# A change to a kernel

A Trainium2 kernel in Tile. Each change is traced through the code before it is run; then its result is given, and at the end why.

## The inputs

From the reference program:

~~~python
D_MODEL = 2048
BATCH = 1
SEQ = 256
DEPTH = 1
CHUNK = 64
N_META = 16
Q_BLOCK = 128
EPS = 1e-6
D_SSM = D_MODEL // 2
SSM_GROUP = 16
N_SSM_GROUPS = D_SSM // SSM_GROUP
SSM_STATE = 64
DT_MIN = 1e-3
DT_MAX = 1e-1
MLA_HEADS = 8
QK_NOPE = 128
QK_ROPE = 64
V_HEAD = 128
Q_LORA = 512
KV_LORA = 256
D_ATTN = MLA_HEADS * V_HEAD
ROPE_BASE = 10000.0
D_MIX = D_SSM + D_ATTN
D_IN = D_SSM + Q_LORA + KV_LORA + QK_ROPE
D_FF = 5504
CONV_W = 3
_first_inputs = first_inputs
_narrow_inputs = first_inputs
DEPTH_2 = 2
HEAD_DIM = 128
N_MIXERS = 4
HEADS_PER_MIXER = D_MODEL // HEAD_DIM // N_MIXERS
GROUP_WIDTH = HEADS_PER_MIXER * HEAD_DIM
MIX_WIDTH = N_MIXERS * GROUP_WIDTH
ROPE_THETA = 500000.0
ROPE_FRACTION = 4
NSA_KV_WIDTH = HEAD_DIM
NSA_CMP_BLOCK = 32
NSA_CMP_STRIDE = 16
NSA_CMP_HIDDEN = 256
NSA_SLC_BLOCK = 64
NSA_TOPK = 16
NSA_LOCAL_BLOCKS = 2
NSA_WINDOW = 512
DIFF_QK_DIM = HEAD_DIM // 2
D_FF_2 = 5632
CONV_WIDTH = 3
NEG_INF = -1e30
FORCE_SCORE = 1e9
def setup_inputs(seed=0):
    out = dict(first_inputs(seed))
    for name, value in second_inputs(seed + 1).items():
        if name != "x":
            out[name + "_2"] = value
    return out
def setup_inputs(seed=0):
    import zlib
    import numpy as np
    out = dict(_drawn_inputs(seed))
    spreads = {}
    factors = {'lam_re': 3.229,
     'norm_mix_pre_2': 8.0,
     'norm_mix_post_2': 8.0,
     'norm_mlp_pre_2': 8.0,
     'norm_mlp_post_2': 8.0,
     'nsa_pe_k_2': 8.0,
     'nsa_pe_v_2': 8.0,
     'nsa_cmp_k1_2': 8.0,
     'nsa_cmp_k2_2': 8.0,
     'nsa_cmp_v1_2': 8.0,
     'nsa_cmp_v2_2': 7.11,
     'fox_forget_bias_2': 8.0,
     'diff_lambda_2': 8.0,
     'diff_norm_2': 64.0,
     'mlp_conv_b_2': 28.234}
    for name, (base, spread) in spreads.items():
        noise = np.random.default_rng([zlib.crc32(name.encode()), seed]).standard_normal(out[name].shape)
        drawn = base * np.exp(spread * noise) if base else spread * noise
        out[name] = jnp.asarray(drawn.astype(out[name].dtype))
    for name, factor in factors.items():
        out[name] = (out[name] * factor).astype(out[name].dtype)
    return out
~~~

## The kernel

This version passes the check below. Parts that the changes do not touch are left out, as marked.

~~~python
import math
from collections import deque
from contextlib import ExitStack
import numpy as np
import concourse.bass as bass
import concourse.tile as tile
from concourse import mybir
import concourse._compat as _compat
def _quiet(msg, *args, **kwargs):
    kwargs.pop("level", None)
_compat.warn_once_per_call_stack = _quiet
_compat.log.warn_once_per_call_stack = _quiet
# ... lines 13 to 15 left out
OP = mybir.AluOpType
AX = mybir.AxisListType
PSUM = bass.MemoryType.PSUM
# ... lines 19 to 21 left out
L = 272
LQ = 258
S = 256
# ... lines 25 to 32 left out
def _stream1(i):
# ... lines 34 to 54 left out
    for g in range(2):
        for h in range(2):
            out.append(_blk(w, range(4 * h, 4 * h + 4), _tiles(*range(4 * g, 4 * g + 4))))
    for t in range(0, 16, 2):
        out.append(_blk(wo, range(8), _tiles(t, t + 1)))
    w = i["w_up"][0]
    for t in range(NP1):
        for h in range(2):
            out.append(_blk(w, range(8 * h, 8 * h + 8), _tiles(t, NP1 + t)))
    out += _down(i["w_down"][0], NP1)
    return np.ascontiguousarray(np.stack(out), dtype=np.float32)
def _down(w, n):
    out = [w[k * 128:(k + 1) * 128] for k in range(n - 4)]
    for j in range(4):
        out.append(_blk(w, range(n - 4, n), np.arange(j * 512, j * 512 + 512)))
    return out
A_SEQ = [0, 3, 1, 2]
def _stream2(i, l):
    out = []
    w = i["w_in_2"][l]
    ar = np.arange
    def group(cols):
        for h in range(4):
# ... lines 78 to 80 left out
            out.append(u)
# ... lines 82 to 88 left out
    for m in A_SEQ:
        for g in (0, 1):
            out.append(_blk(w, range(4 * m, 4 * m + 4), ar(512 * g, 512 * g + 512)))
    for m in A_SEQ:
        out.append(_blk(w, range(4 * m, 4 * m + 4), ar(1024, 1536)))
    for p in (12, 14):
        for h in range(2):
            out.append(_blk(w, range(8 * h, 8 * h + 8), _tiles(p, p + 1)))
    w = i["mlp_w_up_2"][l]
    for t in range(0, NP2, 2):
        cols = _tiles(t, NP2 + t, t + 1, NP2 + t + 1)
        for h in range(4):
            out.append(_blk(w, range(4 * h, 4 * h + 4), cols))
    out += _down(i["mlp_w_down_2"][l], NP2)
    return np.ascontiguousarray(np.stack(out), dtype=np.float32)
def _cols(v):
    return np.ascontiguousarray(np.asarray(v, np.float32).reshape(-1, 128).T)
def _tables(pos, half, theta_pow, rows):
# ... lines 107 to 109 left out
    return np.cos(ang).T.astype(f), np.sin(ang).T.astype(f)
def _consts1():
    f = np.float32
    inv = (1.0 / (10000.0 ** (np.arange(0, 64, 2, dtype=f) / f(64)))).astype(f)
    ang = np.arange(L, dtype=f)[:, None] * inv[None, :]
    cos, sin = np.cos(ang).T, np.sin(ang).T
    C = np.concatenate([cos] * 4, 0)
    Sn = np.concatenate([sin] * 4, 0)
    R = np.zeros((128, 128), f)
    for b in (0, 64):
        for a in range(32):
            R[b + a, b + a + 32] = -1
            R[b + a + 32, b + a] = 1
    kp = np.arange(L)
    cid = np.where(kp < 16, 0, 1 + (kp - 16) // 64)
    q = np.arange(128)
    mA = np.where(cid[None, :144] <= (1 + q // 64)[:, None], 0, NEG)
    mB = np.where(cid[None, :] <= (3 + q // 64)[:, None], 0, NEG)
# ... lines 128 to 134 stand in the diff
    f = np.float32
    k = np.arange(128)
    q = np.arange(128)
    parts = []
    diag = np.where(k[None, :] <= q[:, None], 0, NEG)
    parts += [("M", np.concatenate([np.zeros((128, 128)), diag], 1))]
    sd = (k[:, None] < q[None, :]).astype(f)
    parts += [("T01", np.concatenate([sd, np.ones((128, 128)), sd], 1))]
    p = []
    for t in range(2):
        nk = 128 * (t + 1)
        kk = nk - 1 - np.arange(nk)
        p.append((kk[None, :] < (128 * t + q)[:, None] - 1).astype(f))
# ... lines 148 to 150 left out
    for g in range(4):
        for r in range(4):
            sel[32 * g + np.arange(15), 32 * r + np.arange(15)] = 1
# ... lines 154 to 156 left out
    for t in range(2):
        ok = (16 * np.arange(15) + 31)[None, :] <= (128 * t + q)[:, None]
# ... lines 159 to 162 left out
    pos = np.arange(S, dtype=f)
    for name, rot, blocks in (("A", 32, (0,)), ("D", 16, (0, 64))):
        half = rot // 2
        inv = (f(500000.0) ** (-np.arange(0, rot, 2, dtype=f) / f(rot))).astype(f)
        ang = pos[:, None] * inv[None, :]
        C = np.ones((128, S), f)
        Sn = np.zeros((128, S), f)
        R = np.zeros((128, 128), f)
        for b in blocks:
            for a in range(half):
                for o in (0, half):
                    C[b + o + a] = np.cos(ang[:, a])
# ... lines 175 to 177 left out
        parts += [("cos" + name, C), ("sin" + name, Sn), ("R" + name, R.T)]
    at, off = {}, 0
    for n, a in parts:
        at[n] = (off, off + a.shape[1])
        off += a.shape[1]
    return np.ascontiguousarray(np.concatenate([a for _, a in parts], 1), dtype=f), at
_C2, C2 = _consts2()
def layout(i):
    i = {k: np.asarray(v) for k, v in i.items()}
    f = np.float32
    A = {}
    h = np.concatenate([i["meta_tokens"], i["x"][0]], 0).T
# ... lines 190 to 199 left out
    A["s5"] = np.concatenate([
        i["lam_re"][0].reshape(32, 128).T, i["lam_im"][0].reshape(32, 128).T,
        np.repeat(i["log_dt"][0].reshape(32, 2).T, 64, axis=0)], 1).astype(f)
    bc = np.zeros((4, 32, 2, 64, 2, 16), f)
    for n, name in enumerate(("b_re", "b_im")):
        b = i[name][0].reshape(32, 2, 64, 16)
        for g in range(2):
            bc[n, :, g, :, g, :] = b[:, g]
    for n, name in enumerate(("c_re", "c_im")):
# ... lines 209 to 211 left out
    bc = bc.reshape(4, 8, 4, 128, 32).transpose(1, 3, 0, 2, 4)
# ... lines 213 to 215 left out
        g2.append(np.concatenate([_cols(i[n][l]) for n in (
            "norm_mix_pre_2", "norm_mix_post_2", "norm_mlp_pre_2", "norm_mlp_post_2", "diff_norm_2")], 1))
# ... lines 218 to 233 left out
        self.k, self.eng, self.fixed, self.per = k, eng, fixed, per
        self.clk = 0.0
# ... lines 236 to 247 left out
class Kern:
    NRAW = 5
    NQ = 8
    def __init__(self, ctx, tc, A, out, parts, taps):
        self.ctx, self.tc, self.nc, self.A, self.out, self.taps = ctx, tc, tc.nc, A, out, taps or {}
# ... lines 253 to 255 left out
        self.V = _Engine(self, nc.vector, 70.0, 1.04)
        self.G = _Engine(self, nc.gpsimd, 130.0, 2.15)
        self.H = _Engine(self, nc.scalar, 170.0, 0.72)
# ... lines 259 to 262 left out
        per = A["w2"].shape[0] // 2
# ... lines 264 to 281 left out
        self.small = self.pool("small", 4)
        pp = self.pool("ps", 1, space=PSUM)
        self.P2 = [pp.tile([128, 2, 512], F32, name="ps%d" % b) for b in range(4)]
        self.B = [self.P2[b // 2][:, b % 2] for b in range(8)]
    def pool(self, name, bufs=1, st=None, **kw):
        return (st or self.ctx).enter_context(self.tc.tile_pool(name=name, bufs=bufs, reuse_waits="tile", **kw))
    def slot(self, name, c, dt=F32R):
        pool = self.xp if name[0] == "x" else self.yp
        return pool.tile([128, L], dt, name="%s%d" % (name, c))
# ... lines 291 to 312 left out
    def side(self, gen):
        s = _Side(gen)
        self.sides.append(s)
        return s
# ... lines 317 to 321 left out
    def after(self, *engines, extra=150):
        return max([e.clk for e in engines]) + extra - self.t
    def mm(self, out, lhsT, rhs, start=True, stop=True, n=None, **kw):
        n = n or out.shape[-1]
        c = max(107.0, n / 2.4) * (4 if lhsT.dtype == F32 else 1)
        self.t += c
        self.nc.tensor.matmul(out, lhsT, rhs, start=start, stop=stop, skip_group_check=True, **kw)
    def tr(self, out, in_):
        k = in_.shape[0]
        self.t += 109.0
        self.nc.tensor.transpose(out, in_, self.ident[:k, :k])
# ... lines 333 to 341 left out
    def split(self):
# ... lines 343 to 350 left out
        src = r[:, j * f:(j + 1) * f]
        self.H.activation(h[:, :f], src, AF.Copy)
        self.V.clk = max(self.V.clk, self.H.clk)
# ... lines 354 to 363 left out
        h, l, at = self.ready.popleft()
# ... lines 365 to 370 left out
        nc.tensor.matmul(acc, wh, xh, start=start, stop=False, skip_group_check=True)
        nc.tensor.matmul(acc, wl, xh, start=False, stop=False, skip_group_check=True)
        nc.tensor.matmul(acc, wh, xl, start=False, stop=stop, skip_group_check=True)
# ... lines 374 to 378 left out
        acc = self.acc4(b, n)
# ... lines 380 to 403 left out
    def m2(self, b, xh, xl, f, pre=None):
        acc = [self.B[b + t][:, :f] for t in range(2)]
        for k in range(16):
            h, l = self.next()
            for t in range(2):
                ts = slice(t * 128, t * 128 + 128)
# ... lines 410 to 412 left out
    def split_act(self, hi, lo, src, gain):
        if gain is None:
            self.H.activation(hi, src, AF.Copy)
            self.V.tensor_tensor(lo, src, hi.bitcast(F32), OP.subtract)
        else:
            self.H.activation(hi, src, AF.Copy, scale=gain)
            self.V.scalar_tensor_tensor(lo, src, gain, hi.bitcast(F32), OP.mult, OP.subtract)
    def square(self, acc, src, first, eng=None):
        if first:
            self.H.activation(acc, src, AF.Square)
        else:
            n = acc.shape[-1]
            sq = self.work.tile([128, L], F32, name="sq")
            self.H.activation(sq[:, :n], src, AF.Square)
            (eng or self.G).tensor_tensor(acc, acc, sq[:, :n], OP.add)
    def stats(self, acc, n, nfeat, bank, rB, r_tok=None):
        nt = -(-n // 128)
        r = r_tok if r_tok is not None else self.small.tile([128, 4], F32, name="rtok")
        ms = self.small.tile([128, 4], F32, name="ms")
        w = [min(128, n - 128 * t) for t in range(nt)]
        for t in range(nt):
            self.mm(bank[:w[t], t:t + 1], acc[:, 128 * t:128 * t + w[t]], self.ones[:, 0:1])
        full = sum(x == 128 for x in w)
        spans = [(128, 0, full)] + ([(w[-1], full, full + 1)] if full < nt else [])
        for p, a, b in spans:
            self.V.tensor_scalar(ms[:p, a:b], bank[:p, a:b], 1.0 / nfeat, EPS, OP.mult, OP.add)
            self.G.tensor_tensor(r[:p, a:b], ms[:p, a:b], self.mhalf[:p, a:b], OP.pow)
        yield 1900
        for t in range(nt):
            self.tr(bank[:, 64 + 128 * t:64 + 128 * t + w[t]], r[:w[t], t:t + 1].to_broadcast([w[t], 128]))
        self.H.activation(rB[:, :n], bank[:, 64:64 + n], AF.Copy)
# ... lines 444 to 453 left out
    def block1(self):
        nc, A = self.nc, self.A
        V, G, H = self.V, self.G, self.H
# ... lines 457 to 465 left out
        gn = dict(mix=g[:, 0:16], ffn=g[:, 16:32], fin=g[:, 32:48], qa=g[:, 48:52], kva=g[:, 52:54],
                  ossm=g[:, 54:62], oattn=g[:, 62:70], dsk=g[:, 70:78], bglu=g[:, 78:86])
        nc.gpsimd.dma_start(self.ident, A["ident"])
        mx = ExitStack()
        self.yp = self.pool("y1", 1, mx)
        yh, yl = [None] * 16, [None] * 16
        sp = self.pool("s1", 1, mx)
        sp2 = self.pool("s1b", 2, mx)
        s5p = sp.tile([128, 96], F32, name="s5p")
        nc.gpsimd.dma_start(s5p, A["s5"])
        c1 = sp.tile([128, 1488], F32, name="c1")
# ... lines 477 to 483 stand in the diff
        kn, qn = [None] * 8, [None] * 8
        kpe = sp.tile([128, L], F32, name="kpe")
        rB = sp.tile([128, L], F32, name="rB1")
        acc0 = self.work.tile([128, L], F32, name="acc")
        def chunk(c):
# ... lines 489 to 495 stand in the diff
                state["c"] += 1
        xs272 = lambda k, a: (self.xh[k], self.xl[k])
        xs258 = lambda k, a: (self.xh[k][:, 14:L], self.xl[k][:, 14:L])
        tg = [0]
# ... lines 500 to 511 stand in the diff
            self.pair(acc, 16, xs272, pre if t == 0 else None)
            if t == 0:
                ev["first"] = self.side(first_evac(acc))
            else:
# ... lines 516 to 522 stand in the diff
        qah = lambda c: (qa_[c][0][:, :LQ], qa_[c][1][:, :LQ])
        for t in range(0, 4, 2):
            acc = [b[:, :LQ] for b in banks()]
            self.pair(acc, 16, xs258)
            for a in range(2):
                raw = self.work.tile([128, L], F32, name="ra")[:, :LQ]
                V.tensor_tensor(raw, acc[a], rB[:, 14:L], OP.mult)
                self.square(accq[:, :LQ], raw, t + a == 0)
                self.split_act(*qah(t + a), raw, gn["qa"][:, t + a:t + a + 1])
        rqB = sp.tile([128, L], F32, name="rqB")
        rkB = sp.tile([128, L], F32, name="rkB")
        rkt = sp.tile([128, 4], F32, name="rkt")
        sq_ = self.side(self.stats(accq[:, :LQ], LQ, 512, self.B[7], rqB))
        acck = self.work.tile([128, L], F32, name="acc")
        kv_ = [(self.slot("yh", 12 + c), self.slot("yl", 12 + c)) for c in range(2)]
        kvh = lambda c: kv_[c]
        acc = [b[:, :L] for b in banks()]
        self.pair(acc, 16, xs272)
        for a in range(2):
            raw = self.work.tile([128, L], F32, name="ra")
            V.tensor_tensor(raw, acc[a], rB, OP.mult)
            self.square(acck, raw, a == 0)
            self.split_act(*kvh(a), raw, gn["kva"][:, a:a + 1])
        sk_ = self.side(self.stats(acck, L, 256, self.B[7], rkB, rkt))
        acc = banks()[0][:, :L]
        for i in range(4):
            h, l = self.next()
            for kk in range(4):
                k = 4 * i + kk
                c = slice(kk * 128, kk * 128 + 128)
                self.mm3(acc, h[:, c], l[:, c], self.xh[k], self.xl[k], k == 0, k == 15)
            self.pump()
        V.tensor_tensor(kpe, acc, rB, OP.mult)
        def rope(dst, n, c0):
            yield self.after(V)
            bank = self.B[7][:, :n]
            self.mm(bank, cc["R"], dst)
            a = self.work.tile([128, L], F32, name="ra")[:, :n]
            V.tensor_tensor(a, bank, cc["sin"][:, c0:c0 + n], OP.mult)
            G.tensor_tensor(dst, dst, cc["cos"][:, c0:c0 + n], OP.mult)
            V.tensor_tensor(dst, dst, a, OP.add)
        ropes = [self.side(rope(kpe, L, 0))]
        xq = lambda k, a: qah(k)
        for t in range(0, 12, 2):
            acc = [b[:, :LQ] for b in banks()]
# ... lines 568 to 570 left out
            for a in range(2):
                if t < 8:
                    qn[t + a] = self.slot("xl", 8 + t + a, F32)
                dst = qn[t + a][:, :LQ] if t < 8 else qpe[:, t - 8 + a]
                V.tensor_tensor(dst, acc[a], rqB[:, :LQ], OP.mult)
                if t >= 8:
                    ropes.append(self.side(rope(dst, LQ, 14)))
        xk = lambda k, a: kvh(k)
        for t in range(0, 8, 2):
# ... lines 580 to 583 left out
            for a in range(2):
                kn[t + a] = self.slot("xh", 8 + t + a, F32)
                V.tensor_tensor(kn[t + a], acc[a], rkB, OP.mult)
        wid = (128, 128, 16)
        for hf in range(2):
            accs = [self.B[b] for b in ((0, 1, 2) if hf == 0 else (3, 0, 1))]
            for k in range(2):
                h, l = self.next()
                kh, kl = kvh(k)
                for t in range(3):
                    ts = slice(128 * t, 128 * t + wid[t])
                    self.mm3(accs[t][:wid[t], :], kh[:, ts], kl[:, ts], h, l, k == 0, k == 1)
                self.pump()
            for t in range(3):
                w = wid[t]
                H.activation(vv[:w, t, hf * 512:hf * 512 + 512], accs[t][:w, :], AF.Copy, scale=rkt[:w, t:t + 1])
        self.run_until(lambda: all(r.done for r in ropes))
        accb = self.work.tile([128, L], F32, name="acc")[:, :LQ]
        self.mla(sp, cc, qn, qpe, kn, kpe, vv, yh, yl, accb, gn["oattn"])
        rbB = sp.tile([128, L], F32, name="rbB")
        sb_ = self.side(self.stats(accb, LQ, 1024, self.B[3], rbB))
# ... lines 605 to 607 left out
        xo = lambda base: (lambda k, a: (yh[base + k][:, :LQ], yl[base + k][:, :LQ]))
        for t in range(0, 16, 2):
            acc = [b[:, :LQ] for b in banks()]
            self.pair(acc, 8, xo(8))
            if t == 0:
                self.run_until(lambda: sb_.done)
            for a in range(2):
                tmp = self.work.tile([128, L], F32, name="ra")[:, :LQ]
                xc = self.X[:, t + a, 14:L]
                V.tensor_tensor(tmp, acc[a], rbB[:, :LQ], OP.mult)
                G.tensor_tensor(xc, xc, tmp, OP.add)
        self.run_until(lambda: s5.done)
# ... lines 620 to 626 stand in the diff
                gsplit(state["c"])
                state["c"] += 1
        for gq in range(2):
            acc = self.s4(4 * gq, range(8), lambda k: (self.xh[k][:, :LQ], self.xl[k][:, :LQ]), LQ, gpre if gq == 0 else None)
            for a in range(4):
                j = 4 * gq + a
# ... lines 633 to 640 stand in the diff
        sa_ = self.side(self.stats(acca, LQ, 1024, self.B[7], raB))
        accf = self.work.tile([128, L], F32, name="acc")[:, :LQ]
        for t in range(0, 16, 2):
            acc = [b[:, :LQ] for b in banks()]
            self.pair(acc, 8, xo(0))
            if t == 0:
                self.run_until(lambda: sa_.done)
            for a in range(2):
                c = t + a
                tmp = self.work.tile([128, L], F32, name="ra")[:, :LQ]
                xc = self.X[:, c, 14:L]
                V.tensor_tensor(tmp, acc[a], raB[:, :LQ], OP.mult)
# ... lines 653 to 655 left out
                self.split_act(a_[:, :LQ], b_[:, :LQ], xc, gn["ffn"][:, c:c + 1])
        mx.close()
        ff = ExitStack()
        fp = self.pool("f1", 1, ff)
# ... lines 660 to 664 left out
        sf_ = self.side(self.stats(accf, LQ, D, self.B[7], rfB))
        xf = lambda k, a: (self.xh[k][:, 2 * a:LQ], self.xl[k][:, 2 * a:LQ])
        for j in range(NP1):
            b = banks()
            acc = [b[0][:, :LQ], b[1][:, :S]]
# ... lines 670 to 672 left out
            gt = fp2.tile([128, LQ], F32, name="gt")
            V.tensor_tensor(gt, acc[0], rfB[:, :LQ], OP.mult)
            vt = fp2.tile([128, S], F32, name="vt")
            V.tensor_tensor(vt, acc[1], rfB[:, 2:LQ], OP.mult)
            cv = self.conv(fp2, gt, cw[:, j], "cv")
            sg = fp2.tile([128, S], F32, name="sg")
            H.activation(sg, cv, AF.Silu)
            G.tensor_tensor(hh[:, j], sg, vt, OP.mult)
        self.down(fp2, hh, NP1)
        accx = self.work.tile([128, L], F32, name="acc")[:, :S]
# ... lines 683 to 688 left out
        self.now(self.stats(accx, S, D, self.B[0], rxB))
        def upd(c):
            xc = self.X[:, c, CB:L]
            V.scalar_tensor_tensor(xc, xc, gn["fin"][:, c:c + 1], rxB[:, :S], OP.mult, OP.mult)
# ... lines 693 to 695 left out
        V = self.V
# ... lines 697 to 702 left out
    def hsplit(self, pool, hh, k):
        a = pool.tile([128, S], F32R, name="hhh", bufs=5)
        b = pool.tile([128, S], F32R, name="hhl", bufs=5)
        self.split_act(a, b, hh[:, k], None)
        return a, b
    def down(self, pool, hh, n):
        acc = [self.B[a // 2][:, (a % 2) * 256:(a % 2) * 256 + S] for a in range(16)]
        q = deque([self.hsplit(pool, hh, 0)])
        for k in range(n - 4):
            q.append(self.hsplit(pool, hh, k + 1))
            xh, xl = q.popleft()
            for j in range(4):
                h, l = self.next()
                for a in range(4):
                    c = slice(a * 128, a * 128 + 128)
# ... lines 718 to 720 left out
    def down_tail(self, pool, hh, n, evac):
        acc = self.dacc
        xs = [self.dq.popleft()]
        pend = None
        for j in range(4):
            for i in range(4):
                if len(xs) < 4:
                    xs.append(self.hsplit(pool, hh, n - 4 + len(xs)))
                h, l = self.next()
                for a in range(4):
                    c = slice(a * 128, a * 128 + 128)
# ... lines 732 to 747 stand in the diff
        c1 = 6.28125
        c2 = float(np.float32(TWO_PI - c1))
        c3 = TWO_PI - c1 - c2
        for c in (c1, c2, c3):
            V.scalar_tensor_tensor(th, n, -c, th, OP.mult, OP.add)
        V.tensor_scalar(fr, th, 1.0 / TWO_PI, None, OP.mult)
        sc = 6.283185
        V.tensor_scalar(fr, fr, 0.5, -0.5, OP.min, OP.max)
        H.activation(t0, fr, AF.Sin, scale=0.5 * sc)
# ... lines 757 to 851 stand in the diff
        BIG = 3.0e38
        pm = sp.tile([128, 16], F32, name="pmt")
        lane = []
        for i in range(2):
            f = [self.slot(("xh", "xl")[i], c, F32) for c in range(4)]
            lane.append(dict(zb=f[0], za=f[1][:, 0:144], sm=f[1][:, 144:160], pt0=f[2][:, :LQ], pt1=f[3][:, :S],
                             pt2=f[1][:, 144:272], b=(self.B[2 * i], self.B[2 * i + 1])))
            f = sp.tile([128, 8], F32, name="msm%d" % i)
            lane[i]["sm"] = f
            V.memset(lane[i]["pt0"][:, 0:2], 0.0)
            V.memset(lane[i]["pt1"][:, 0:128], 0.0)
        mt, mu = self.slot("xh", 4, F32), self.slot("xl", 4, F32)
        qm, zq, km = mt[:, 0:16], mt[:, 16:32], mt[:, 32:160]
        z, p16, s, k8 = mu[:16, 0:128], mu[:16, 128:144], mt[:16, 160:168], self.slot("xh", 5, F32)[:, 0:128]
# ... lines 866 to 872 left out
        V.tensor_copy(km.rearrange("p (h k) -> p h k", h=8), kpe[:, None, 0:16].to_broadcast([128, 8, 16]))
        bank = self.B[0]
        self.mm(bank[:16, 0:128], qm, k8, True, False)
        self.mm(bank[:16, 0:128], zq, km, False, True)
        V.tensor_tensor_reduce(z, bank[:16, 0:128], cc["mm"][:16], -scale, BIG, OP.add, OP.min, s[:, 0:1])
        H.activation(z, z, AF.Exp, bias=s[:, 0:1], scale=-1.0, accum_out=s[:, 1:2])
        V.reciprocal(s[:, 2:3], s[:, 1:2])
        V.tensor_scalar(z, z, s[:, 2:3], None, OP.mult)
        V.tensor_reduce(p16, z.rearrange("p (h k) -> p k h", k=16), AX.X, OP.add)
        self.tr(bank[:16, 128:144], p16)
        V.tensor_copy(pm[:16], bank[:16, 128:144])
        def head(h, ln):
            a, b = ln["b"]
            za, zb, sm, pt0, pt1, pt2 = ln["za"], ln["zb"], ln["sm"], ln["pt0"], ln["pt1"], ln["pt2"]
            half = slice(64 * (h % 2), 64 * (h % 2) + 64)
            ap = h // 2
            q0, q1 = slice(2, 130), slice(130, 258)
            self.mm(a[:, 0:144], qn[h][:, q0], kn[h][:, 0:144], True, False)
            self.mm(a[:, 0:144], qpe[half, ap, q0], kpe[half, 0:144], False, True)
            self.mm(a[:, 144:416], qn[h][:, q1], kn[h], True, False)
            self.mm(a[:, 144:416], qpe[half, ap, q1], kpe[half], False, True)
            V.tensor_tensor_reduce(za, a[:, 0:144], cc["mask"][:, 0:144], -scale, BIG, OP.add, OP.min, sm[:, 0:1])
            H.activation(za, za, AF.Exp, bias=sm[:, 0:1], scale=-1.0, accum_out=sm[:, 2:3])
            V.tensor_tensor_reduce(zb, a[:, 144:416], cc["mask"][:, 144:416], -scale, BIG, OP.add, OP.min, sm[:, 1:2])
            H.activation(zb, zb, AF.Exp, bias=sm[:, 1:2], scale=-1.0, accum_out=sm[:, 3:4])
            yield self.after(V, H)
            V.reciprocal(sm[:, 4:6], sm[:, 2:4])
            V.tensor_scalar(za, za, sm[:, 4:5], None, OP.mult)
            V.tensor_scalar(zb, zb, sm[:, 5:6], None, OP.mult)
            yield self.after(V)
            self.tr(b[:, 0:128], za[:, 0:128])
            self.tr(b[:, 128:256], zb[:, 0:128])
            self.tr(b[:, 256:384], zb[:, 128:256])
            self.tr(a[:16, 0:128], za[:, 128:144])
            self.tr(a[:16, 128:256], zb[:, 256:272])
            V.tensor_copy(pt0[:16, 0:2], pm[:16, 2 * h:2 * h + 2])
            H.activation(pt0[:, 2:258], b[:, 0:256], AF.Copy)
            V.tensor_copy(pt1[:, 128:256], b[:, 256:384])
            V.tensor_copy(pt1[:16, 0:128], a[:16, 0:128])
            H.activation(pt2[:16], a[:16, 128:256], AF.Copy)
            yield self.after(V, H)
            hs = slice(128 * h, 128 * h + 128)
            O = a[:, 0:LQ]
            self.mm(O, vv[:, 0, hs], pt0, True, False)
            self.mm(O[:, 2:258], vv[:, 1, hs], pt1, False, False)
            self.mm(O[:, 130:258], vv[:16, 2, hs], pt2[:16], False, True)
            yh[8 + h], yl[8 + h] = self.slot("yh", 8 + h), self.slot("yl", 8 + h)
            self.split_act(yh[8 + h][:, :LQ], yl[8 + h][:, :LQ], O, gain[:, h:h + 1])
            self.square(accb, O, h == 0)
            yield 300
        def lanes(i):
            for h in range(i, 8, 2):
                yield from head(h, lane[i])
        ss = [self.side(lanes(0)), self.side(lanes(1))]
        self.run_until(lambda: all(s.done for s in ss))
    def layer(self, l, upd, last):
        nc, A = self.nc, self.A
        V, G, H = self.V, self.G, self.H
# ... lines 931 to 934 left out
        acc = self.work.tile([128, L], F32, name="acc")[:, :S]
# ... lines 936 to 956 left out
        yh = yp.tile([128, 12, S], F32R, name="yh2")
        yl = yp.tile([128, 12, S], F32R, name="yl2")
        def ys(k, a=0):
# ... lines 960 to 970 left out
        at = ExitStack()
        sp = self.pool("a1_", 1, at)
        sp2 = self.pool("a2_", 2, at)
        lp = self.pool("a4_", 4, at)
        self.lp, self.sp, self.sp2 = lp, sp, sp2
        a2 = sp.tile([128, 836], F32, name="a2t")
        nc.gpsimd.dma_start(a2, A["a2"][l])
        rB = sp.tile([128, S], F32, name="rB2")
        rt = sp.tile([128, 4], F32, name="rt2")
        E = dict(l=l, a2=a2, ys=ys, dn=dn)
# ... lines 981 to 1048 left out
        accm = self.work.tile([128, L], F32, name="acc")[:, :S]
# ... lines 1050 to 1075 left out
        accf = self.work.tile([128, L], F32, name="acc")[:, :S]
# ... lines 1077 to 1111 left out
        accy = self.work.tile([128, L], F32, name="acc")[:, :S]
# ... lines 1113 to 1126 left out
    def rope(self, dst, src, n, kind):
        V, G = self.V, self.G
        c2 = self.c2
        bc = lambda ap: ap[:, None, :].to_broadcast([128, 2, S])
# ... lines 1131 to 1148 left out
        V, H = self.V, self.H
        sp = self.sp
# ... lines 1151 to 1159 left out
        H.activation(a, a, AF.Exp, scale=-1.0)
        H.activation(a, a, AF.Ln, bias=1.0)
        V.scalar_tensor_tensor(x, x, 0.0, a, OP.min, OP.subtract)
        E["logf"] = x
    def compress(self, E, aux):
        V, G, H, nc = self.V, self.G, self.H, self.nc
        sp, sp2, c2, a2, l = self.sp, self.sp2, self.c2, E["a2"], E["l"]
        tb = self.tb
        hT = [sp.tile([128, 2, n], F32, name="hidT%d" % n) for n in (16, 128)]
        for w in range(2):
            pe = a2[:, 260 + 32 * w:292 + 32 * w]
            src = aux[:, w]
# ... lines 1172 to 1201 left out
        ps = self.B[b[0]]
# ... lines 1203 to 1217 left out
    def probs(self, bank, q, k, z, sm, scale, mul=None, bias=None):
        V, H = self.V, self.H
# ... lines 1220 to 1226 left out
        M = self.c2("M")
# ... lines 1228 to 1236 left out
        V = self.V
        V.tensor_scalar(z[:, 0:128], z[:, 0:128], sm[:, 4:5], None, OP.mult)
        V.tensor_scalar(z[:, 128:384], z[:, 128:384], sm[:, 5:6], None, OP.mult)
    def turn(self, bank, z, pt, mask=None):
# ... lines 1241 to 1249 left out
    def mix_a(self, E, q, qr, aux, vsw, sides):
        V, G, H = self.V, self.G, self.H
        sp, c2 = self.sp, self.c2
        scale = 128.0 ** -0.5
# ... lines 1254 to 1284 left out
        def heads(hs):
            yield lambda: sides["rk"].done
            for h in hs:
# ... lines 1288 to 1290 left out
                for i in range(2):
                    z = self.lp.tile([128, 384], F32, name="z", bufs=3)
                    sm = self.lp.tile([128, 8], F32, name="sm", bufs=8)
# ... lines 1294 to 1302 left out
                rows = slice(32 * h, 32 * h + 32)
# ... lines 1304 to 1310 left out
    def mix_c(self, E, q, k, v):
        V, H = self.V, self.H
# ... lines 1313 to 1325 left out
        def heads(hs):
            yield lambda: "c" in ready
            for h in hs:
# ... lines 1329 to 1331 left out
                sm = self.lp.tile([128, 8], F32, name="sm", bufs=8)
# ... lines 1333 to 1347 left out
        V, H = self.V, self.H
# ... lines 1349 to 1377 left out
    def mix_d(self, E, q, k, v, ok):
        V, G, H = self.V, self.G, self.H
        sp = self.sp
        scale = 64.0 ** -0.5
# ... lines 1382 to 1392 left out
        def heads(hs):
            yield ok
            for h in hs:
                b = yield from self.take(2)
                zs, sms = [], []
                for i in range(2):
                    z = self.lp.tile([128, 384], F32, name=("z", "pt")[i], bufs=3 + i)
                    sm = self.lp.tile([128, 8], F32, name="sm", bufs=8)
# ... lines 1401 to 1417 left out
                sm = self.lp.tile([128, 8], F32, name="sm", bufs=8)
# ... lines 1419 to 1435 left out
    def block2(self, parts, upd):
        nc, A = self.nc, self.A
        self.g2 = []
        for l in range(2):
            self.g2.append(self.keep.tile([128, 65], F32, name="g2_%d" % l))
# ... lines 1441 to 1449 left out
def build(tc, A, out, parts=("b1", "l0", "l1"), taps=None, x_in=None):
# ... lines 1451 to 1469 left out
    A = {n[3:-5]: nc.dram_tensor(n, a.shape, mybir.dt.from_np(a.dtype), kind="ExternalInput").ap() for n, a in arrays.items()}
# ... lines 1471 to 1476 left out
~~~

## The check

Each version is built for the chip and then run in the instruction-level simulator with its race detector on. The run must end, and the outputs must be finite and agree with the reference within bounds. A version can fail by a data race, a semaphore race, a deadlock, NaN or inf, wrong values, a read of memory that it has not written, or a refusal by the build. The simulator fills memory that was never written with NaN and refuses most reads of bytes that still belong to an earlier tile. Tile gives a tile its slot at its first write; tiles of one tag take their slots in the order in which the code first writes them, while other ready work may be reordered; a deadlock over slots is found when the kernel is built.

## Change 1, to the kernel above

~~~diff
--- before.py
+++ after.py
@@ -128,7 +128,7 @@
     mm = np.full((128, 128), NEG, f)
     for h in range(8):
         mm[2 * h:2 * h + 2, 16 * h:16 * h + 16] = 0
-    iota = np.broadcast_to(np.arange(L) - 136.0, (128, L))
+    iota = np.broadcast_to(np.arange(L) - 68.0, (128, L))
     return np.ascontiguousarray(np.concatenate([C, Sn, R.T, mA, mB, mm, iota], 1), dtype=f)
 C1 = dict(cos=(0, 272), sin=(272, 544), R=(544, 672), mask=(672, 1088), mm=(1088, 1216), iota=(1216, 1488))
 def _consts2():
@@ -477,7 +477,7 @@
         nc.gpsimd.dma_start(c1, A["c1"])
         cc = {k: c1[:, a:b] for k, (a, b) in C1.items()}
         u = [self.slot("yh", c, F32) for c in range(8)]
-        h4 = [[self.slot("yl", 2 * j + r, F32) for r in range(2)] for j in range(4)]
+        ysm = [None] * 8
         Xf = self.X.rearrange("p c n -> p (c n)")
         vv = Xf[:, 0:3072].rearrange("p (t n) -> p t n", t=3)
         qpe = Xf[:, 3072:3072 + 4 * LQ].rearrange("p (a n) -> p a n", a=4)
@@ -489,7 +489,7 @@
             xc = self.X[:, c]
             self.split_act(*self.newx(c), xc, gn["mix"][:, c:c + 1])
             self.square(acc0, xc, c == 0)
-        state = dict(u=0, g=0, c=0)
+        state = dict(u=0, s5=0, c=0)
         def pre(i):
             while state["c"] < min(16, 2 * i + 4):
                 chunk(state["c"])
@@ -500,12 +500,14 @@
         def banks():
             tg[0] ^= 1
             return [self.B[2 * tg[0]], self.B[2 * tg[0] + 1]]
-        s5 = self.side(self.s5(sp, sp2, s5p, cc, u, h4, gn, state))
+        s5 = self.side(self.s5(sp, sp2, s5p, cc, u, ysm, gn, state))
+        two = lambda ap: ap.rearrange("p (j r) -> p r j", r=2)
+        two_ = lambda ap: ap.rearrange("p (r j) -> p r j", r=2)
         ev = {}
         def first_evac(acc):
             yield from self.stats(acc0, L, D, self.B[7], rB)
             for a in range(2):
-                V.tensor_tensor(u[a], acc[a], rB, OP.mult)
+                V.tensor_tensor(two_(u[a]), two(acc[a]), two(rB), OP.mult)
             state["u"] = 2
         for t in range(0, 8, 2):
             acc = [b[:, :L] for b in banks()]
@@ -516,7 +518,7 @@
                 if t == 2:
                     self.run_until(lambda: ev["first"].done)
                 for a in range(2):
-                    V.tensor_tensor(u[t + a], acc[a], rB, OP.mult)
+                    V.tensor_tensor(two_(u[t + a]), two(acc[a]), two(rB), OP.mult)
                 state["u"] = t + 2
         accq = self.work.tile([128, L], F32, name="acc")
         qa_ = [(self.slot("yh", 8 + c), self.slot("yl", 8 + c)) for c in range(4)]
@@ -620,7 +622,8 @@
         acca = self.work.tile([128, L], F32, name="acc")[:, :LQ]
         def gsplit(c):
             a, b = self.newx(c)
-            self.split_act(a[:, :LQ], b[:, :LQ], u[c][:, 14:L], None)
+            H.activation(ysm[c], ysm[c], AF.Gelu_apprx_tanh)
+            self.split_act(a[:, :LQ], b[:, :LQ], ysm[c][:, 14:L], None)
         state["c"] = 0
         def gpre(i):
             while state["c"] < min(8, i + 3):
@@ -633,8 +636,9 @@
                 sg = self.work.tile([128, L], F32, name="ra")[:, :LQ]
                 H.activation(sg, acc[a], AF.Sigmoid, bias=gn["bglu"][:, j:j + 1])
                 ya = self.work.tile([128, L], F32, name="ra")[:, :LQ]
-                V.tensor_tensor(ya, sg, u[j][:, 14:L], OP.mult)
-                yh[j], yl[j] = self.slot("yh", j), self.slot("yl", j)
+                V.tensor_tensor(ya, sg, ysm[j][:, 14:L], OP.mult)
+                yh[j] = self.slot("yl", 4) if j == 0 else self.slot("yh", j - 1)
+                yl[j] = self.slot("yh", 7) if j == 0 else self.slot("yl", j - 1 if j < 5 else j)
                 self.square(acca, ya, j == 0, V)
                 self.split_act(yh[j][:, :LQ], yl[j][:, :LQ], ya, gn["ossm"][:, j:j + 1])
         raB = sp.tile([128, L], F32, name="rqB")
@@ -732,16 +736,21 @@
                     self.mm3(acc[4 * j + a], h[:, c], l[:, c], *xs[i], False, i == 3)
             for a in range(4):
                 evac(4 * j + a, acc[4 * j + a])
-    def s5(self, sp, sp2, s5p, cc, u, h4, gn, state):
+    def s5(self, sp, sp2, s5p, cc, u, ys, gn, state):
         V, G, H, nc = self.V, self.G, self.H, self.nc
-        prm = sp.tile([128, 12, 32], F32, name="s5prm")
-        P = [prm[:, a] for a in range(12)]
+        J = L // 2
+        prm = sp.tile([128, 16, 32], F32, name="s5prm")
+        P = [prm[:, a] for a in range(16)]
         lre, lim, ldt = s5p[:, 0:32], s5p[:, 32:64], s5p[:, 64:96]
-        dt, r, th, n, sn, cs, t0, t1, fre, fim, fr, den = P
-        H.activation(dt, ldt, AF.Exp)
+        dt, r, th, n, sn, cs, t0, t1, fre, fim, fr, r2, gre, gim, lr, li = P
+        e = self.small.tile([128, 2], F32, name="e")
+        V.memset(e, math.e)
+        eb = e[:, 0:1].to_broadcast([128, 32])
+        G.tensor_tensor(dt, eb, ldt, OP.pow)
         V.tensor_tensor(t0, lre, dt, OP.mult)
         V.tensor_tensor(th, lim, dt, OP.mult)
-        H.activation(r, t0, AF.Exp)
+        G.tensor_tensor(r, eb, t0, OP.pow)
+        V.tensor_tensor(r2, r, r, OP.mult)
         M = 12582912.0
         V.tensor_scalar(n, th, 1.0 / TWO_PI, M, OP.mult, OP.add)
         V.tensor_scalar(n, n, M, None, OP.subtract)
@@ -757,95 +766,174 @@
         H.activation(sn, fr, AF.Sin, scale=sc)
         V.tensor_tensor(t0, t0, t0, OP.mult)
         V.tensor_scalar(cs, t0, -2.0, 1.0, OP.mult, OP.add)
-        V.tensor_tensor(cs, cs, r, OP.mult)
-        V.tensor_scalar(cs, cs, -1.0, None, OP.add)
-        V.tensor_tensor(sn, sn, r, OP.mult)
+        V.tensor_tensor(lr, cs, r, OP.mult)
+        V.tensor_tensor(li, sn, r, OP.mult)
+        V.tensor_scalar(cs, lr, -1.0, None, OP.add)
         V.tensor_tensor(t0, lre, lre, OP.mult)
         V.tensor_tensor(t1, lim, lim, OP.mult)
         V.tensor_tensor(t0, t0, t1, OP.add)
-        V.reciprocal(den, t0)
-        V.tensor_tensor(t0, cs, lre, OP.mult)
-        V.tensor_tensor(t1, sn, lim, OP.mult)
-        V.tensor_tensor(t0, t0, t1, OP.add)
-        V.tensor_tensor(fre, t0, den, OP.mult)
-        V.tensor_tensor(t0, sn, lre, OP.mult)
-        V.tensor_tensor(t1, cs, lim, OP.mult)
-        V.tensor_tensor(t0, t0, t1, OP.subtract)
-        V.tensor_tensor(fim, t0, den, OP.mult)
+        V.reciprocal(n, t0)
+        def cmul(ore, oim, are, aim, bre, bim):
+            V.tensor_tensor(t0, are, bre, OP.mult)
+            V.tensor_tensor(t1, aim, bim, OP.mult)
+            V.tensor_tensor(ore, t0, t1, OP.subtract)
+            V.tensor_tensor(t0, are, bim, OP.mult)
+            V.tensor_tensor(t1, aim, bre, OP.mult)
+            V.tensor_tensor(oim, t0, t1, OP.add)
+        V.tensor_tensor(sn, n, lre, OP.mult)
+        V.scalar_tensor_tensor(dt, n, -1.0, lim, OP.mult, OP.mult)
+        cmul(fre, fim, cs, li, sn, dt)
+        cmul(gre, gim, fre, fim, lr, li)
+        V.tensor_scalar(fr, fr, 2.0, None, OP.mult)
+        V.tensor_scalar(n, fr, M, M, OP.add, OP.subtract)
+        V.tensor_tensor(fr, fr, n, OP.subtract)
         yield 0
-        def weights(ct):
-            bc = sp.tile([128, 4, 128], F32, name="bc")
-            nc.gpsimd.dma_start(bc, self.A["bc"][ct].rearrange("p (a n) -> p a n", a=4))
+        m0 = [sp.tile([128, 128], F32, name="s5m%d" % i) for i in range(2)]
+        for m in m0:
+            G.memset(m, 0.0)
+        wts = {}
+        def weights():
             b4 = lambda ap: ap.rearrange("p (j c) -> p j c", j=4)
-            fb = lambda f: f[:, 4 * ct:4 * ct + 4][:, :, None].to_broadcast([128, 4, 32])
-            w = sp2.tile([128, 5, 128], F32, name="s5w")
-            tm = sp.tile([128, 3, 128], F32, name="s5tm")
-            yield 2500
-            for o, (f0, f1, op) in enumerate(((fre, fim, OP.subtract), (fim, fre, OP.add))):
-                G.tensor_tensor(b4(tm[:, o]), b4(bc[:, 0]), fb(f0), OP.mult)
-                G.tensor_tensor(b4(tm[:, 2]), b4(bc[:, 1]), fb(f1), OP.mult)
-                G.tensor_tensor(tm[:, o], tm[:, o], tm[:, 2], op)
-            yield 3000
-            bank = self.B[7]
-            self.tr(bank[:, 0:128], tm[:, 0])
-            self.tr(bank[:, 128:256], tm[:, 1])
-            H.activation(w[:, 0:2].rearrange("p a n -> p (a n)"), bank[:, 0:256], AF.Copy)
-            H.activation(w[:, 2:4].rearrange("p a n -> p (a n)"), bc[:, 2:4].rearrange("p a n -> p (a n)"), AF.Copy)
-            H.activation(w[:, 4], bc[:, 3], AF.Copy, scale=-1.0)
-            return w
-        def table(p):
+            for ct in range(8):
+                yield lambda: ct <= state["s5"] + 1
+                bc = sp.tile([128, 4, 128], F32, name="bc")
+                nc.gpsimd.dma_start(bc, self.A["bc"][ct].rearrange("p (a n) -> p a n", a=4))
+                fb = lambda f: f[:, 4 * ct:4 * ct + 4][:, :, None].to_broadcast([128, 4, 32])
+                sm = sp.tile([128, 2, 4, 2, 32], F32, name="s5sm")
+                tm = sp.tile([128, 128], F32, name="s5tm")
+                C = sp2.tile([128, 4, 128], F32, name="s5C")
+                yield 2500
+                H.activation(C[:, 0], bc[:, 2], AF.Copy)
+                H.activation(C[:, 1], bc[:, 3], AF.Copy, scale=-1.0)
+                for par, (a, b) in enumerate(((gre, gim), (fre, fim))):
+                    for ri, (f0, f1, op) in enumerate(((a, b, OP.subtract), (b, a, OP.add))):
+                        o = sm[:, ri, :, par]
+                        G.tensor_tensor(o, b4(bc[:, 0]), fb(f0), OP.mult)
+                        G.tensor_tensor(b4(tm), b4(bc[:, 1]), fb(f1), OP.mult)
+                        G.tensor_tensor(o, o, b4(tm), op)
+                    yield lambda: G.clk <= self.t + 3000
+                for ri, (f0, f1, op) in enumerate(((lr, li, OP.add), (li, lr, OP.subtract))):
+                    o = b4(C[:, 2 + ri])
+                    G.tensor_tensor(o, b4(bc[:, 2]), fb(f0), OP.mult)
+                    G.tensor_tensor(b4(tm), b4(C[:, 1]), fb(f1), OP.mult)
+                    if ri == 0:
+                        G.tensor_tensor(o, o, b4(tm), OP.add)
+                    else:
+                        G.tensor_tensor(o, b4(tm), o, OP.subtract)
+                yield self.after(G)
+                bank = self.B[7]
+                BT = sp2.tile([128, 2, 2, 128], F32, name="s5B")
+                for ri in range(2):
+                    for h in range(2):
+                        self.tr(bank[:, 256 * ri + 128 * h:256 * ri + 128 * h + 128], sm[:, ri, 2 * h:2 * h + 2].rearrange("p j r c -> p (j r c)"))
+                H.activation(BT.rearrange("p a b n -> p (a b n)"), bank, AF.Copy)
+                yield self.after(H)
+                for ri in range(2):
+                    for j in range(4):
+                        rows = slice(32 * j, 32 * j + 32)
+                        self.mm(bank[rows, 0:32], sm[:, ri, j, 1], C[:, ri, rows], ri == 0, ri == 1, tile_position=(0, 32 * j))
+                        self.t -= 300
+                m = m0[ct % 2]
+                for j in range(4):
+                    rows = slice(32 * j, 32 * j + 32)
+                    V.tensor_copy(m[rows, rows], bank[rows, 0:32])
+                wts[ct] = (BT, C, m)
+                yield 0
+        def table(s):
             T = sp2.tile([128, 2, L], F32, name="T")
             a = sp.tile([128, L], F32, name="tba")
             n = sp.tile([128, L], F32, name="tbn")
-            H.activation(a, cc["iota"], AF.Copy, scale=fr[:, p:p + 1])
+            for i in range(2):
+                H.activation(a[:, J * i:J * i + J], cc["iota"][:, :J], AF.Copy, scale=fr[:, 2 * s + i:2 * s + i + 1])
+            V.clk = max(V.clk, H.clk)
             V.tensor_scalar(n, a, M, M, OP.add, OP.subtract)
             V.tensor_tensor(a, a, n, OP.subtract)
+            H.clk = max(V.clk, H.clk)
             H.activation(n, a, AF.Sin, scale=0.5 * sc)
             H.activation(T[:, 1], a, AF.Sin, scale=sc)
             H.activation(n, n, AF.Square)
             H.activation(T[:, 0], n, AF.Identity, scale=-2.0, bias=1.0)
             return T
+        ps = self.P2[2]
+        Es = {}
+        def load(ct):
+            for b in range(2):
+                E = sp2.tile([128, J], F32, name="s5e%d" % b)
+                for i in range(2):
+                    for par in range(2):
+                        nc.scalar.dma_start(E[64 * i + 32 * par:64 * i + 32 * par + 32], u[ct][64 * b + 32 * i:64 * b + 32 * i + 32, J * par:J * par + J])
+                Es[2 * ct + b] = E
+        def bu(s):
+            BT = wts[s // 2][0]
+            for i in range(2):
+                rows = slice(64 * i, 64 * i + 64)
+                for ri in range(2):
+                    self.mm(ps[:, ri, J * i:J * i + J], BT[rows, ri, s % 2], Es[s][rows])
+        self.side(weights())
         T = table(0)
-        ps = self.P2[2]
-        for ct in range(8):
-            w = yield from weights(ct)
-            yield lambda: state["u"] > ct
-            for j in range(4):
-                p = 4 * ct + j
-                rows = slice(32 * j, 32 * j + 32)
-                self.mm(ps[:, 0, :L], w[rows, 0], u[ct][rows])
-                self.mm(ps[:, 1, :L], w[rows, 1], u[ct][rows])
-                Tn = table(p + 1) if p < 31 else None
+        h4 = {}
+        for s in range(16):
+            ct = s // 2
+            if s == 0:
+                yield lambda: state["u"] > 0
+                load(0)
+                yield 2500
+                yield lambda: 0 in wts
+                bu(0)
                 yield 300
-                Ab = sp.tile([128, 2, 2, L], F32, name="s5ab")
-                V.tensor_tensor(Ab[:, 0], ps[:, :, :L], T, OP.mult)
-                V.tensor_tensor(Ab[:, 1], ps[:, :, :L], T[:, 1::-1], OP.mult)
-                W = sp.tile([128, 2, L], F32, name="s5wr")
-                V.tensor_tensor(W[:, 0], Ab[:, 0, 0], Ab[:, 0, 1], OP.add)
-                V.tensor_tensor(W[:, 1], Ab[:, 1, 0], Ab[:, 1, 1], OP.subtract)
-                sr = sp.tile([128, 2, L], F32, name="s5s")
-                rb = r[:, p:p + 1].to_broadcast([128, L])
-                V.tensor_tensor_scan(sr[:, 0], rb, W[:, 0], 0.0, OP.mult, OP.add)
-                V.tensor_tensor_scan(sr[:, 1], rb, W[:, 1], 0.0, OP.mult, OP.add)
-                yield 0
-                Pb = sp.tile([128, 2, 2, L], F32, name="s5pb")
-                G.tensor_tensor(Pb[:, 0], sr, T, OP.mult)
-                G.tensor_tensor(Pb[:, 1], sr, T[:, 1::-1], OP.mult)
-                G.tensor_tensor(h4[j][0], Pb[:, 0, 0], Pb[:, 0, 1], OP.add)
-                G.tensor_tensor(h4[j][1], Pb[:, 1, 0], Pb[:, 1, 1], OP.subtract)
-                T = Tn
-                yield lambda: self.G.clk <= self.t + 4000
-            yield self.after(G)
-            y = self.B[6][:, :L]
-            for rr, wi in ((0, 2), (1, 4)):
-                for j in range(4):
-                    rows = slice(32 * j, 32 * j + 32)
-                    self.mm(y[rows], w[:, wi, rows], h4[j][rr], start=rr == 0, stop=rr == 1, tile_position=(0, 32 * j))
-                    self.t -= 320
-            yield 600
-            V.scalar_tensor_tensor(u[ct], u[ct], gn["dsk"][:, ct:ct + 1], y, OP.mult, OP.add)
-            H.activation(u[ct], u[ct], AF.Gelu_apprx_tanh)
-            state["g"] = ct + 1
+            Ab = sp.tile([128, 2, 2, L], F32, name="s5ab")
+            V.tensor_tensor(Ab[:, 0], ps[:, :, :L], T, OP.mult)
+            V.tensor_tensor(Ab[:, 1], ps[:, :, :L], T[:, 1::-1], OP.mult)
+            w_ = self.after(V, extra=0)
+            if s % 2 == 0 and ct < 7 and state["u"] > ct + 1:
+                load(ct + 1)
+            W = sp.tile([128, 2, L], F32, name="s5wr")
+            V.tensor_tensor(W[:, 0], Ab[:, 0, 0], Ab[:, 0, 1], OP.add)
+            V.tensor_tensor(W[:, 1], Ab[:, 1, 0], Ab[:, 1, 1], OP.subtract)
+            yield w_
+            if s < 15:
+                if (s + 1) not in Es:
+                    yield lambda: state["u"] > (s + 1) // 2
+                    load((s + 1) // 2)
+                    yield 2500
+                yield lambda: (s + 1) // 2 in wts
+                bu(s + 1)
+            sr = sp2.tile([128, 2, L], F32, name="s5s")
+            for i in range(2):
+                rb = r2[:, 2 * s + i:2 * s + i + 1].to_broadcast([128, J])
+                for ri in range(2):
+                    c = slice(J * i, J * i + J)
+                    V.tensor_tensor_scan(sr[:, ri, c], rb, W[:, ri, c], 0.0, OP.mult, OP.add)
+            Tn = table(s + 1) if s < 15 else None
+            yield lambda: G.clk <= self.t + 3000
+            G.clk = max(G.clk, V.clk)
+            Pb = sp.tile([128, 2, 2, L], F32, name="s5pb")
+            G.tensor_tensor(Pb[:, 0], sr, T, OP.mult)
+            G.tensor_tensor(Pb[:, 1], sr, T[:, 1::-1], OP.mult)
+            b = s % 2
+            h4[b] = [self.slot("yl", 2 * b + r_, F32) for r_ in range(2)]
+            G.tensor_tensor(h4[b][0], Pb[:, 0, 0], Pb[:, 0, 1], OP.add)
+            G.tensor_tensor(h4[b][1], Pb[:, 1, 0], Pb[:, 1, 1], OP.subtract)
+            T = Tn
+            if b == 1:
+                yield self.after(G)
+                BT, C, m = wts[ct]
+                bank = self.B[6]
+                self.mm(bank[:, 0:J], m, u[ct][:, 0:J], True, False)
+                for o, wi, n_ in ((0, 2, J - 1), (J, 0, J)):
+                    for ri in range(2):
+                        for j in range(4):
+                            rows = slice(32 * j, 32 * j + 32)
+                            src = h4[j // 2][ri][:, J * (j % 2):J * (j % 2) + n_]
+                            self.mm(bank[rows, o + J - n_:o + J], C[:, wi + ri, rows], src, False, ri == 1, tile_position=(0, 32 * j))
+                            self.t -= 320
+                yield 500
+                ys[ct] = self.slot("yl", 4, F32) if ct == 0 else self.slot("yh", ct - 1, F32)
+                yv = ys[ct].rearrange("p (j r) -> p j r", r=2)
+                for par in range(2):
+                    V.scalar_tensor_tensor(yv[:, :, par], u[ct][:, J * par:J * par + J], gn["dsk"][:, ct:ct + 1],
+                                           bank[:, J * par:J * par + J], OP.mult, OP.add)
+                state["s5"] = ct + 1
     def mla(self, sp, cc, qn, qpe, kn, kpe, vv, yh, yl, accb, gain):
         V, G, H, nc = self.V, self.G, self.H, self.nc
         scale = 1.0 / math.sqrt(192.0)
~~~

### Trace

1. The hunks in order.
- `iota`: centre 136 becomes 68, for J = 136.
- `h4` list becomes `ysm`; `state["g"]` becomes `state["s5"]`.
- `u` is written de-interleaved through `two_`, even tokens in columns 0:136, odd in 136:272.
- `gsplit` and the GLU read `ysm`; Gelu moves; `yh[j]`, `yl[j]` take shifted tags.
- `s5` parameters: `prm` 16 rows, `e`, `pow` on G, `r2`, `gre/gim`, `lr/li`, `fr` doubled.
- `weights` becomes a side generator: `sm`, `C`, `BT`, `m0`, bank `B[7]`.
- `load` (tags `s5e0/1`), `bu` into `P2[2]`, 16 trips, output matmuls into `B[6]`, `ys[ct]`.

2. Parameters. `e` is written by `V.memset` before G reads it. G's operands are all SBUF, and `OP.pow` on G computes e^ldt and e^t0. `sn` is overwritten only after `li = sn*r`. `sn = n*lre`, `dt = -n*lim` is 1/lambda, so f = (lambda_bar-1)/lambda and g = f*lambda_bar. `cmul` outputs never alias its inputs. `fr` becomes 2*fr reduced to [-0.5, 0.5], the phase of lambda_bar squared, matching `r2`. The `iota` centre is a constant phase per state and cancels between the rotation and its inverse.

3. `load` against `BT`. `sm[:, ri, 2h:2h+2]` flattens as (j, par, c), so row 64i+32par+c of `BT[:, ri, h]` is state tile j = 2h+i. `E[64i+32par ...]` for b receives `u[ct]` rows 64b+32i (j = 2b+i), columns `J*par`. Par 0 (even token) meets g, par 1 meets f: h[2k+1] = lambda_bar² h[2k-1] + g B u[2k] + f B u[2k+1]. For s = 5: ct 2, b 1, tiles 10, 11 = 2s+i, the indices used for `fr` and `r2`. The four DMAs cover all 128 rows. `(s+1) in Es` is tested before `bu`, so `E` is always written first.

4. Output arithmetic. `C[:,0]` = c_re, `C[:,1]` = -c_im. `C[:,2]` = c_re*lr - c_im*li, and `C[:,3]` = -c_im*lr - c_re*li = -Im(c*lambda_bar). The even half writes columns 1:136 from `src[:, 0:135]`, so token 2k takes h[2k-1]. The direct term `m` is Re(fB*C) on 32x32 diagonal blocks, with zeros elsewhere from `G.memset`. `m0[ct % 2]` is rewritten for ct+2 only once `state["s5"] >= ct+1`, after the matmul that read it was traced.

5. PSUM bits in `B[6]`. `mm(bank[:, 0:J], m, ..., True, False)` covers 128 partitions and clears the bank's bits on all four quadrants, setting columns 0:136. The first group adds onto 1:136. The second group, `start` False, finds columns 136:272 clear, overwrites at ri 0 and adds at ri 1, as the Trainium skill (PSUM — Partial Sum Buffer) states for a matmul without the first flag. In `B[7]` each `j` starts its own quadrant at ri 0, with no `yield` before the copies into `m`. The transposes and the copy into `BT` are likewise traced together, so `stats` and `rope` on `B[7]` do not interleave inside them.

6. Tags `yh`/`yl` (one slot each). `ys[0]` takes `yl4`, unused before. `ys[ct]` takes `yh(ct-1)`, whose tile `u[ct-1]` was last read in trip ct-1. `h4[b]` retakes `yl0..3` after the previous output matmuls. In the GLU, `yh[j]` takes the tag of `ysm[j]` after `ya` read it; `yl[0]` takes `yh7` (`u[7]`, finished); `yl[1..4]` take `yl0..3`, `yl[5..7]` take `yl5..7`. With gq = 0, `gpre` traces `gsplit` of all eight before any evacuation. Each tile's readers precede its successor's first write, so no slot cycle forms here.

7. Two-slot tags. `C` and `BT` for ct+2 are written after `state["s5"] = ct+1`, past the last reads of ct. `T(s+1)` replaces `T(s-1)`, read by G in trip s-1. `s5e0` for ct+1 replaces ct-1, read by `bu(2ct-2)`. All releases lie earlier in the trace.

8. Do two row tiles write one bank at once in `bu`? The loop gives, in issue order:
- i 0, ri 0: rows 0:64, `ps[:, 0, 0:136]`, bank `B[4]`.
- i 0, ri 1: rows 0:64, `ps[:, 1, 0:136]`, bank `B[5]`.
- i 1, ri 0: rows 64:128, `ps[:, 0, 136:272]`, bank `B[4]`.
- i 1, ri 1: rows 64:128, `ps[:, 1, 136:272]`, bank `B[5]`.
`BT[rows]` and `Es[s][rows]` start at partition 0 or 64, which fixes the row tile. Each output spans all 128 partitions, so every quadrant of `B[4]` gets writes from both row tiles. The Trainium skill (PSUM — Partial Sum Buffer) says different row tiles may not access one bank together, that software must synchronise them, and that disjoint columns do not help. Tile gives two TensorE instructions on one PSUM tile queue order only, which does not cover row tiles. The Trainium skill (TensorE: Matmul & The Clock Gate) states that matmuls on different row groups run concurrently, starting a few ns apart. No other engine reads `ps` between the four matmuls, and the column ranges 0:136 and 136:272 do not overlap. In the removed code, a V read of `ps` stood between row tile j and j+1. In `mla`, a full-array matmul precedes each half-row matmul, and each lane keeps one half. Nothing orders the third matmul against the first in `bu(0)`.

9. Values in `bu`: every matmul has `start=True`; the later start clears bits only and no group accumulates, so columns 0:136 keep their data.

10. Space: `sp2` grows by about 6.5 KiB per partition (`s5C`, `s5B`, `s5e*`, doubled `s5s`, less `s5w`); the other pools' lines are left out, so no total can be formed.

11. Weighing. Arithmetic, first writes and slots close. A refusal for space would come first but no printed line shows it. The unordered writes from row tiles 0 and 64 into `B[4]` and `B[5]` stand in every `bu` call, first at `bu(0)`. The forecast is a PSUM bank conflict reported as a data race; a pass remains possible if the matmul into the other bank between them counts as separation.

Verdict before the run: it fails with a data race (chance of passing: 30 in 100).

### Result

The version failed with a data race.

~~~text
PsumBankConflict: PSUM bank conflict (core 0): PE WRITE(ps2_87) and the earlier PE WRITE(ps2_87) both use PSUM bank 4, partitions 0-31, and nothing orders them: the earlier instruction is PE instruction #319 and engine PE is only synchronized with PE instructions through #286. PSUM collision: two Tensor Engine matmuls from different row tiles (stationary operands at SBUF partitions 0 and 64, tiling mode 64x128) write the same PSUM bank quadrant (partitions 0-127 and 0-127) without ordering. The PE array runs different row tiles of one tiling mode concurrently; on trn2 this is NRT error 1004 (PSUM_COLLISION) at 4 or more fp32 columns per matmul and silently wrong sums at 1-2 columns.
Prior Instruction I-831 :  PE Matmult wait:S[DMAHW5_49]>=48 out=[dt.float32@ps2_87_set:[[1024, 128], [1, 136]]] in=[dt.float32@s5e0_640_set:[[136, 64], [1, 136]], dt.float32@s5B_772_set:[[512, 64], [1, 128]]] start_tensor_calc=True stop_tensor_calc=True tile_size=(64, 128) tile_position=(0, 0) 
Current Instruction I-833 :  PE Matmult wait:S[DMAHW0_49]>=64 out=[dt.float32@ps2_87_set+136:[[1024, 128], [1, 136]]] in=[dt.float32@s5e0_640_set+8704:[[136, 64], [1, 136]], dt.float32@s5B_772_set+32768:[[512, 64], [1, 128]]] start_tensor_calc=True stop_tensor_calc=True tile_size=(64, 128) tile_position=(64, 0) 
~~~

## Trying a fix

Step 8 found this. I-831 is `bu(0)` with i 0, ri 0 (position (0, 0), columns 0:136); I-833 is i 1, ri 0 (position (64, 0), offset 136), both in bank 4. Only queue order joins them. The fix gives each row tile of `bu` its own bank.

~~~diff
--- before.py
+++ after.py
@@ -869,5 +869,5 @@
                 rows = slice(64 * i, 64 * i + 64)
                 for ri in range(2):
-                    self.mm(ps[:, ri, J * i:J * i + J], BT[rows, ri, s % 2], Es[s][rows])
+                    self.mm(ps[:, i, J * ri:J * ri + J], BT[rows, ri, s % 2], Es[s][rows])
         self.side(weights())
         T = table(0)
@@ -883,6 +883,8 @@
                 yield 300
             Ab = sp.tile([128, 2, 2, L], F32, name="s5ab")
-            V.tensor_tensor(Ab[:, 0], ps[:, :, :L], T, OP.mult)
-            V.tensor_tensor(Ab[:, 1], ps[:, :, :L], T[:, 1::-1], OP.mult)
+            for ri in range(2):
+                for k in range(2):
+                    V.tensor_tensor(Ab[:, k, ri].rearrange("p (i c) -> p i c", i=2), ps[:, :, J * ri:J * ri + J],
+                                    T[:, ri ^ k].rearrange("p (i c) -> p i c", i=2), OP.mult)
             w_ = self.after(V, extra=0)
             if s % 2 == 0 and ct < 7 and state["u"] > ct + 1:
~~~

`B[4]` now receives only row tile 0 and `B[5]` only row tile 64; matmuls of one row tile stay in queue order. The four products read both banks and restore the (ri, i, c) layout in `Ab`, so the values are unchanged. No tile or byte is added. The first run stopped at `bu(0)`, so later trips, slot reuse and final values are untested. Steps 4 to 7 support them, and a pass is likely. Chance of passing: 82 in 100.

The patched version passed the check.

The run confirms that one bank for each row tile removes the conflict, and that `Ab` still gets the right values; the patched version was not run on a chip. It cures the fault, adds no order between the row tiles, and gives up only two wide products for four narrower ones. "`B[4]` now receives only row tile 0" holds for `bu`; `down` also writes there, with full-array matmuls. No other printed place needs mending.

## Why change 1 failed

The rule comes from the Trainium skill (PSUM — Partial Sum Buffer): software must synchronise matmuls from different row tiles of one tiling mode that write one bank quadrant. Before the change, `V.tensor_tensor(Ab[:, 0], ps[:, :, :L], T, OP.mult)` read `ps` between one row tile's matmuls and the next one's. The fault is not one of the simulator alone: at 136 fp32 columns per matmul, page and message both give error 1004 on trn2.

The trace in hindsight. Step 8 decided it: its first and third matmuls are the reported pair.

Step 10 is false: "`sp2` grows by about 6.5 KiB". `s5C` 4096 + `s5B` 4096 + `s5e0/1` 2176 + `s5s` 4352 − `s5w` 5120 = 9600 bytes per partition, or 7424 net of the 2176 that `s5s` frees in `sp`.

Step 6's "`gpre` traces `gsplit` of all eight before any evacuation" rested on the left-out body of `s4`.

The first result settles the doubt of step 11 about separation: the matmul into `B[5]` between the pair does not supply it. The build refused neither version for space or slots, and the patched version passed, so the check found no second fault behind the first.

To carry over. When a change issues matmuls whose operands start at different SBUF partitions (here 0 and 64), list row tile, bank and output partitions for each in issue order. Two row tiles of one tiling mode that write one bank quadrant need something that orders them, such as another engine's access that waits for the first and that the second waits for, or a bank or quadrant each; disjoint columns, or a matmul into another bank in between, do not supply one.
